# A change to a kernel

A Trainium2 kernel in raw Bass for eight cores. Each change is traced through the code before it is run; then its result is given, and at the end why.

## The inputs

From the reference program:

~~~python
D_MODEL = 1024
BATCH = 1
SEQ = 1024
DEPTH = 1
FOURIER_GROUPS = 8
FOURIER_GROUP_DIM = 128
FOURIER_WIDTH = FOURIER_GROUPS * FOURIER_GROUP_DIM
ATTN_HEAD_DIM = 64
N_HEADS = D_MODEL // (2 * ATTN_HEAD_DIM)
QK_WIDTH = N_HEADS * 2 * ATTN_HEAD_DIM
V_WIDTH = N_HEADS * 2 * ATTN_HEAD_DIM
IN_WIDTH = FOURIER_WIDTH + 2 * QK_WIDTH + V_WIDTH
N_BRANCHES = 2
D_FF = ((-(-8 * D_MODEL // 3) + 255) // 256) * 256
PLE_DIM = 256
Q_BLOCK = 128
RMS_EPS = 1e-6
kernel_name = "hybrid_fnet_diffattn_encoder_block"
_drawn_inputs = setup_inputs
def setup_inputs(seed: int = 0) -> dict:
    key = jax.random.key(seed)
    ks = jax.random.split(key, 24)
    f32 = jnp.float32
    def w(k, shape, fan_in):
        return jax.random.normal(k, shape, f32) * (fan_in ** -0.5)
    def gain(k, shape):
        return 1.0 + 0.02 * jax.random.normal(k, shape, f32)
    L = DEPTH
    return {
        "x": jax.random.normal(ks[0], (BATCH, SEQ, D_MODEL), f32),
        "p": jax.random.normal(ks[1], (DEPTH, BATCH, SEQ, PLE_DIM), f32),
        "g_mix": gain(ks[2], (L, D_MODEL)),
        "w_in": w(ks[3], (L, D_MODEL, IN_WIDTH), D_MODEL),
        "lambda_q1": 0.1 * jax.random.normal(ks[4], (L, ATTN_HEAD_DIM), f32),
        "lambda_k1": 0.1 * jax.random.normal(ks[5], (L, ATTN_HEAD_DIM), f32),
        "lambda_q2": 0.1 * jax.random.normal(ks[6], (L, ATTN_HEAD_DIM), f32),
        "lambda_k2": 0.1 * jax.random.normal(ks[7], (L, ATTN_HEAD_DIM), f32),
        "g_subln": gain(ks[8], (L, 2 * ATTN_HEAD_DIM)),
        "w_fourier_out": w(ks[9], (L, FOURIER_WIDTH, D_MODEL), FOURIER_WIDTH),
        "w_attn_out": w(ks[10], (L, V_WIDTH, D_MODEL), V_WIDTH),
        "w_branch_gate": w(ks[11], (L, D_MODEL, N_BRANCHES * D_MODEL), D_MODEL),
        "b_branch_gate": 0.02 * jax.random.normal(ks[12], (L, N_BRANCHES * D_MODEL), f32),
        "w_o": w(ks[13], (L, D_MODEL, D_MODEL), D_MODEL),
        "g_ffn": gain(ks[14], (L, D_MODEL)),
        "w_ffn_gate": w(ks[15], (L, D_MODEL, D_FF), D_MODEL),
        "w_ffn_up": w(ks[16], (L, D_MODEL, D_FF), D_MODEL),
        "w_ffn_down": w(ks[17], (L, D_FF, D_MODEL), D_FF),
        "g_ple": gain(ks[18], (L, D_MODEL)),
        "w_ple_gate": w(ks[19], (L, D_MODEL, D_MODEL), D_MODEL),
        "w_ple_proj": w(ks[20], (L, PLE_DIM, D_MODEL), PLE_DIM),
        "g_final": gain(ks[21], (D_MODEL,)),
    }
def setup_inputs(seed=0):
    import zlib
    import numpy as np
    out = dict(_drawn_inputs(seed))
    spreads = {}
    factors = {'g_mix': 3.477,
     'lambda_k1': 4.497,
     'lambda_q2': 4.742,
     'g_subln': 6.993,
     'b_branch_gate': 8.0,
     'g_ffn': 4.655,
     'g_ple': 8.0,
     'g_final': 2.75}
    for name, (base, spread) in spreads.items():
        noise = np.random.default_rng([zlib.crc32(name.encode()), seed]).standard_normal(out[name].shape)
        drawn = base * np.exp(spread * noise) if base else spread * noise
        out[name] = __import__('jax').numpy.asarray(drawn.astype(out[name].dtype))
    for name, factor in factors.items():
        out[name] = (out[name] * factor).astype(out[name].dtype)
    return out
~~~

## The kernel

This version passes the check below. Parts that the changes do not touch are left out, as marked.

~~~python
from contextlib import ExitStack
import concourse.bass as bass
from concourse import mybir
F32 = mybir.dt.float32
F32R = mybir.dt.float32r
ALU = mybir.AluOpType
ACT = mybir.ActivationFunctionType
CORES = 8
P = 128
SEQ = 1024
D = 1024
KT = D // P
TT = SEQ // P
HALF = 512
MIRROR = P // 2
GROUPS = 8
HEADS = 8
HD = 64
PAIRS = HEADS // 2
D_FF = 2816
PLE = 256
EPS = 1e-6
LAMBDA_INIT = 0.8 - 0.6
NJ = -(-D_FF // HALF)
FF_WIDTH = [min(HALF, D_FF - HALF * j) for j in range(NJ)]
CHUNK = 1024
HI_SLOTS = 6
RAW_SLOTS = 10
def column_chunks(name, c0, width=HALF):
    per = CHUNK // width
    return [(name, per * q, per, c0, width) for q in range(KT // per)]
def row_chunks(name, first, count):
    return [(name, r, 1, 0, D) for r in range(first, first + count)]
def parts(kind):
    return 4 if kind in "VAO" else 2
def step_weights(s):
    kind, c = s[:2]
    if kind == "PS":
        return [("x", c, 1, 0, D)]
    if kind == "K":
        return column_chunks("w_in", 2 * D + P * c, P) if s[2] == 0 else []
    if kind == "V":
        return column_chunks("w_in", 3 * D + 2 * P * c, 2 * P) if s[2] == 0 else []
    if kind == "D":
        if c >= NJ - 2:
            first, count = {NJ - 2: (4 * c, 2), NJ - 1: (4 * c - 2, 2 + FF_WIDTH[c] // P)}[c]
            return row_chunks("w_ffn_down", first, count) if s[2] == 0 else []
        chunks = row_chunks("w_ffn_down", 4 * c, FF_WIDTH[c] // P)
    elif kind == "PP":
        chunks = row_chunks("w_ple_proj", 0, PLE // P)
    elif kind in ("FG", "FU"):
        chunks = column_chunks({"FG": "w_ffn_gate", "FU": "w_ffn_up"}[kind], HALF * c, FF_WIDTH[c])
    elif kind in COLUMNS:
        name, c0 = COLUMNS[kind]
        chunks = column_chunks(name, c0 + HALF * c)
    else:
        return []
    n = len(chunks) // parts(kind)
    return chunks[n * s[2]:n * (s[2] + 1)]
COLUMNS = {"Q": ("w_in", D), "U": ("w_in", 0), "G": ("w_branch_gate", 0), "F": ("w_fourier_out", 0),
           "A": ("w_attn_out", 0), "O": ("w_o", 0), "PG": ("w_ple_gate", 0)}
FIRST_KEYS = [("K", c, n) for c in range(2) for n in range(2)]
def schedule():
    def unit(kind, c):
        return [(kind, c, n) for n in range(parts(kind))]
    out = FIRST_KEYS + [("PS", t) for t in range(TT - 1)] + [("RT", 0), ("PS", TT - 1)]
    out += [("V", 0, 0), ("AT", 0), ("AT", 1), ("Q", 0, 0), ("Q", 0, 1), ("Q", 1, 0), ("QT", 0), ("Q", 1, 1)]
    out += [("U", 0, 0), ("QT", 1), ("U", 0, 1), ("V", 0, 1), ("U", 1, 0), ("U", 1, 1), ("UT", 0), ("V", 0, 2), ("UT", 1)]
    out += [("G", 0, 0), ("G", 0, 1), ("V", 0, 3), ("CH", 0)]
    out += unit("G", 1) + unit("F", 0) + [("S", 0)] + unit("F", 1)
    for p in range(PAIRS):
        a, b = 2 * p, 2 * p + 1
        if p == 0:
            out += [("T", a, 0), ("S", b), ("T", a, 1)] + unit("G", 2)
        else:
            out += [("V", p, 0), ("T", a, 0), ("S", b), ("T", a, 1), ("V", p, 1), ("V", p, 2)]
        if p < PAIRS - 1:
            out += [("V", p, 3)] if p else []
            out += [("K", a + 2, 0), ("PV", a), ("T", b, 0), ("OS", a), ("K", a + 2, 1), ("ON", a), ("T", b, 1),
                    ("K", b + 2, 0), ("S", a + 2), ("PV", b), ("OS", b), ("K", b + 2, 1), ("ON", b)]
        else:
            out += [("oT", 0), ("V", p, 3), ("A", 0, 0), ("PV", a), ("T", b, 0), ("OS", a), ("A", 0, 1), ("ON", a),
# ... lines 83 to 91 left out
SCHEDULE = schedule()
STEP = {s: i for i, s in enumerate(SCHEDULE)}
STREAM, USER = [], []
FIRST, COUNT = {}, {}
# ... lines 96 to 99 left out
N_CHUNKS = len(STREAM)
STREAM_AT = {j: n for n, j in enumerate(j for j in range(N_CHUNKS) if STREAM[j][0] != "x")}
MERGES = {("A", 0, 3): 0, ("A", 1, 3): 1}
MAKES_CHUNKS = {_s: _after[0][-1] != "T" and _after[0] not in ("CH", "OS", "ON")
                and _after not in MERGES and _second not in MERGES
                for _s, _after, _second in zip(SCHEDULE, SCHEDULE[1:] + [("end",)], SCHEDULE[2:] + [("end",)] * 2)}
TURN = {}
# ... lines 107 to 111 left out
GATES = {("G", 1, 0): 0, ("F", 0, 0): 1, ("A", 1, 1): 2, ("G", 3, 1): 3}
T_AT = {s: n for n, s in enumerate(s for s in SCHEDULE if s[0] == "T")}
K_AT = {s: n for n, s in enumerate(s for s in TURN if s[0] == "K")}
ST_AT = {s: n for n, s in enumerate(s for s in SCHEDULE if s[0] in ("oT", "mT", "x1T", "pT", "gT", "x2T"))}
ST_BANK = {"oT": (2, 3), "mT": (2, 3), "x1T": (0, 1), "pT": (4,), "gT": (6, 7) * 3, "x2T": (6, 7)}
def used_up():
    done, count = {}, 0
    for s in SCHEDULE:
        if s[0] in ("K", "V", "PS"):
            pass
        elif s[:2] == ("D", NJ - 1):
            count += COUNT[(*s[:2], 0)] if s[2] == 1 else 0
        else:
            count += COUNT[s]
        done[s] = count
    return done
USED = used_up()
def last_step(j):
    s = USER[j]
    if s[0] == "K":
        return (*s[:2], 1)
    if s[0] == "V":
        return (*s[:2], 3)
    if s[:2] == ("D", NJ - 1):
        return (*s[:2], 1)
    return s
def freed_by(j):
    s = USER[j]
    if s[0] == "K":
        return "k_done", 2 * s[1] + 2
    if s[0] == "V":
        return "v_done", 4 * s[1] + 4
    if s[0] == "PS":
        return "a_done", s[1] + 1 if s[1] < TT - 1 else TT + 1
    last = last_step(j)
    return "chunk_done", USED[last] - (FIRST[s] + COUNT[s] - 1 - j)
def homes(pool, chunks):
    free = {at: (-1 if step is None else STEP[step], event) for at, step, event in pool}
    out = {}
    for j in chunks:
        at = min(free, key=lambda a: free[a][0])
        out[j] = (at, *free[at])
        free[at] = (STEP[last_step(j)], freed_by(j))
    return out
LAST_S, LAST_V = ("S", HEADS - 1), ("V", PAIRS - 1, 3)
HI_POOL = [(64 + 4 * r, None, None) for r in range(HI_SLOTS)]
RAW_POOL = [(88 + 4 * r, None, None) for r in range(RAW_SLOTS)]
RAW_POOL += [(at, LAST_S, ("score_done", 2 * HEADS)) for at in (184, 188)]
RAW_POOL += [(at, LAST_V, ("v_done", 4 * PAIRS)) for at in (8, 12, 16, 20)]
HI_HOME = homes(HI_POOL, range(N_CHUNKS))
RAW_HOME = homes(RAW_POOL, [j for j in range(N_CHUNKS) if USER[j][0] != "PS"])
def loads(j):
    return sum(RAW_HOME[i][0] == RAW_HOME[j][0] for i in RAW_HOME if i <= j)
def makes_until(s):
    here = STEP[s]
    n = 0
    while n < N_CHUNKS and HI_HOME[n][1] <= here:
        n += 1
    return n
def needed_until(s):
    ahead = SCHEDULE[STEP[s] + 1:STEP[s] + 2]
    return min(makes_until(s), max([0] + [FIRST[a] + COUNT[a] for a in ahead if COUNT[a]]))
def tiles(ap):
    return ap.rearrange("p (f c) -> p f c", c=P)
def encoder_layer(nc, x, xt, p, stream, g_mix, g_cols, lambda_q1, lambda_k1, lambda_q2, lambda_k2, g_subln,
# ... lines 177 to 179 left out
    with ctx:
        arena_bytes = 212736
        ctx.enter_context(nc.sbuf_tensor("arena", [P, arena_bytes // 4], F32))
        base = 16512
        def place(name, at, shape, dt=F32):
            size = 4
            for n in shape[1:]:
                size *= n
            assert at % 32 == 0 and at + size <= arena_bytes, (name, at, size)
            return nc.alloc_sbuf_tensor_at(name, shape, dt, offset=base + at)
        def sem(name):
            return ctx.enter_context(nc.semaphore(name))
        K = 1024
        h_hi = place("h_hi", 0, [P, TT, KT, P], F32R)
        h_lo = place("h_lo", 32 * K, [P, TT, KT, P], F32R)
        w_hi_buf = {at: place(f"w_hi{at}", at * K, [P, CHUNK], F32R) for at, _, _ in HI_POOL}
        w_raw = {at: place(f"w_raw{at}", at * K, [P, CHUNK]) for at, _, _ in RAW_POOL}
        w_lo_buf = {at: place(f"w_lo{at}", at * K, [P, CHUNK], F32R) for at, _, _ in RAW_POOL}
        xt_tiles = [place(f"xt_tile{k}", (144 + 4 * k) * K, [P, SEQ]) for k in range(KT)]
        x_tiles = [place(f"x_tile{t}", (144 + 4 * t) * K, [P, D]) for t in range(TT)]
        xs_lo = [place(f"xs_lo{t}", (144 + 4 * t) * K, [P, D], F32R) for t in range(TT)]
        x_squares = [place(f"x_squares{r}", (128 + 4 * r) * K, [P, D]) for r in range(4)]
        pos_raw = place("pos_raw", 192 * K, [P, TT, P])
        pos_lo = place("pos_lo", 192 * K, [P, TT, P], F32R)
        pos_hi = place("pos_hi", 196 * K, [P, TT, P], F32R)
        q_nat = place("q_nat", 196 * K, [P, D])
        gain_mix = place("gain_mix", 176 * K, [P, D])
        rstd_row = place("rstd_row", 188 * K, [P, SEQ])
        at_hi = place("at_hi", 160 * K, [P, KT, P], F32R)
        at_lo = place("at_lo", 164 * K, [P, KT, P], F32R)
        a_nat = place("a_nat", 172 * K, [P, D])
        u_nat = place("u_nat", 168 * K, [P, D])
        ut = place("ut", 172 * K, [P, GROUPS, P])
        b1_hi = place("b1_hi", 160 * K, [P, GROUPS, P], F32R)
        b2_hi = place("b2_hi", 164 * K, [P, GROUPS, P], F32R)
        b1 = place("b1", 176 * K, [P, GROUPS, P])
        b1_lo = place("b1_lo", 176 * K, [P, GROUPS, P], F32R)
        b2 = place("b2", 196 * K, [P, GROUPS, P])
        b2_lo = place("b2_lo", 196 * K, [P, GROUPS, P], F32R)
        mixed = place("mixed", 168 * K, [P, GROUPS, MIRROR])
        kept = place("kept", 170 * K, [P, GROUPS, MIRROR])
        chan_raw = place("chan_raw", 192 * K, [P, 2, P])
        chan_lo = place("chan_lo", 192 * K, [P, 2, P], F32R)
        chan_hi = place("chan_hi", 193 * K, [P, 2, P], F32R)
        mask = place("mask", 194 * K, [P, MIRROR])
        ft_hi = place("ft_hi", 168 * K, [P, KT, P], F32R)
        ft_lo = place("ft_lo", 172 * K, [P, KT, P], F32R)
        gate_f = place("gate_f", 200 * K, [P, D])
        gate_a = place("gate_a", 196 * K, [P, D])
        gated_f = place("gated_f", 192 * K, [P, D])
        k_hi = [place(f"k_hi{r}", (128 + 8 * r) * K, [P, SEQ], F32R) for r in range(2)]
        k_lo = [place(f"k_lo{r}", (132 + 8 * r) * K, [P, SEQ], F32R) for r in range(2)]
        k_scaled = [place(f"k_scaled{r}", (132 + 8 * r) * K, [P, SEQ]) for r in range(2)]
        v2 = place("v2", 144 * K, [P, TT, 2, 2 * P], F32R)
        probs = [place(f"probs{c}", (160 + 4 * c) * K, [P, SEQ]) for c in range(2)]
        wt_hi = place("wt_hi", 168 * K, [P, TT, P], F32R)
        wt_lo = place("wt_lo", 172 * K, [P, TT, P], F32R)
        distance = place("distance", 176 * K, [P, SEQ])
        q_hi = place("q_hi", 180 * K, [P, HEADS, P], F32R)
        q_lo = place("q_lo", 184 * K, [P, HEADS, P], F32R)
        o_nat = place("o_nat", 200 * K, [P, D])
        ident = place("ident", 204 * K, [P, P])
        sub_gain = place("sub_gain", 204 * K + 512, [P, P])
        lam_rows = place("lam_rows", 205 * K, [P, 4, HD])
        o_part = place("o_part", 205 * K, [P, P])
        o_sum = place("o_sum", 205 * K + 512, [P, P])
        used = [206 * K]
        def column(name, n):
            used[0] += 32 * (-(-n // 8))
            return place(name, used[0] - 32 * (-(-n // 8)), [P, n])
        x_mean, x_rstd, gain_col = column("x_mean", TT), column("x_rstd", TT), column("gain_col", KT)
        row_max, neg_max, exp_sum = column("row_max", 16), column("neg_max", 16), column("exp_sum", 16)
        inv_sum, coef, o_eps = column("inv_sum", HEADS), column("coef", HEADS), column("o_eps", HEADS)
        o_mean, o_rstd = column("o_mean", HEADS), column("o_rstd", HEADS)
        lam_exp, lam_dot, neg_lam = column("lam_exp", 2), column("lam_dot", 2), column("neg_lam", 1)
        q_scale = column("q_scale", HEADS)
        r_mean, r_rstd = column("r_mean", 4), column("r_rstd", 4)
        r_sum, shifted = column("r_sum", 1), column("shifted", TT + HEADS + 3)
        neg_half, eps_col = column("neg_half", 1), column("eps_col", 1)
        x_own = place("x_own", 128 * K, [P, D])
        gain_ffn = place("gain_ffn", 132 * K, [P, D])
        gain_ple = place("gain_ple", 136 * K, [P, D])
        gain_final = place("gain_final", 140 * K, [P, D])
        p_raw = place("p_raw", 180 * K, [P, PLE])
        pt_hi = place("pt_hi", 181 * K, [P, PLE // P, P], F32R)
        pt_lo = place("pt_lo", 182 * K, [P, PLE // P, P], F32R)
        xg = place("xg", 4 * K, [P, D])
        silu = [place(f"silu{r}", (24 + 2 * r) * K, [P, HALF]) for r in range(2)]
        gu = [place(f"gu{r}", (28 + 2 * r) * K, [P, HALF]) for r in range(2)]
        gt_hi = [place(f"gt_hi{r}", (36 + 2 * r) * K, [P, 4, P], F32R) for r in range(2)]
        gt_lo = [place(f"gt_lo{r}", (40 + 2 * r) * K, [P, 4, P], F32R) for r in range(2)]
        ot_hi = place("ot_hi", 36 * K, [P, KT, P], F32R)
        ot_lo = place("ot_lo", 40 * K, [P, KT, P], F32R)
        mt_hi = place("mt_hi", 24 * K, [P, KT, P], F32R)
        mt_lo = place("mt_lo", 28 * K, [P, KT, P], F32R)
        x1t_hi = place("x1t_hi", 44 * K, [P, KT, P], F32R)
        x1t_lo = place("x1t_lo", 48 * K, [P, KT, P], F32R)
        gated_a = place("gated_a", 52 * K, [P, D])
        merged = place("merged", 56 * K, [P, D])
        x1 = place("x1", 60 * K, [P, D])
        x2 = place("x2", 148 * K, [P, D])
        x2t_hi = place("x2t_hi", 152 * K, [P, KT, P], F32R)
        x2t_lo = place("x2t_lo", 156 * K, [P, KT, P], F32R)
        ple = place("ple", 160 * K, [P, D])
        x3 = place("x3", 164 * K, [P, D])
        junk = place("junk", 168 * K, [P, D])
        x3g = place("x3g", 172 * K, [P, D])
        y = place("y", 176 * K, [P, D])
        banks = ctx.enter_context(nc.psum_tensor("banks", [P, 8, HALF], F32))
        def bank(i, lo=0, hi=HALF):
            return banks[:, i, lo:hi]
        def half(n):
            return slice(n * HALF, (n + 1) * HALF)
        own = (slice(0, HD), slice(HD, P))
        x_in = [sem(f"x_in{t}") for t in range(TT)]
        xt_in = [sem(f"xt_in{k}") for k in range(KT)]
        gain_in, col_in, ident_ld, pos_ld = sem("gain_in"), sem("col_in"), sem("ident_ld"), sem("pos_ld")
        lam_in, q_scale_ld, sub_in = sem("lam_in"), sem("q_scale_ld"), sem("sub_in")
        distance_ld, chan_ld, late_in = sem("distance_ld"), sem("chan_ld"), sem("late_in")
        bias_in = [sem(f"bias_in{n}") for n in range(2)]
        raw_in = {at: sem(f"raw_in{at}") for at in w_raw}
        w_hi, w_lo, chunk_done = sem("w_hi"), sem("w_lo"), sem("chunk_done")
        x_sq, x_inv = sem("x_sq"), sem("x_inv")
        pool_ready, shift_done = sem("pool_ready"), sem("shift_done")
        n_hi, n_lo, rstd_turned, rstd_ready = sem("n_hi"), sem("n_lo"), sem("rstd_turned"), sem("rstd_ready")
        pos_hid, pos_lod = sem("pos_hid"), sem("pos_lod")
        a_done, a_copied = sem("a_done"), sem("a_copied")
        k_done, v_done, turn_read = sem("k_done"), sem("v_done"), sem("turn_read")
        k_scaleds, k_his, k_los, v_his = sem("k_scaleds"), sem("k_his"), sem("k_los"), sem("v_his")
        q_tp, q_his, q_los = sem("q_tp"), sem("q_his"), sem("q_los")
        lam_dots, lam_exped, lam_ready, sub_ready = sem("lam_dots"), sem("lam_exped"), sem("lam_ready"), sem("sub_ready")
        score_done, biased, max_ready, exped = sem("score_done"), sem("biased"), sem("max_ready"), sem("exped")
        inv_done, coef_done, diff_done = sem("inv_done"), sem("coef_done"), sem("diff_done")
        t_done, t_his, t_los = sem("t_done"), sem("t_his"), sem("t_los")
        pv_done, o_parted, o_summed = sem("pv_done"), sem("o_parted"), sem("o_summed")
        o_sq, o_inv, o_done = sem("o_sq"), sem("o_inv"), sem("o_done")
        at_done, at_hid, at_lod = sem("at_done"), sem("at_hid"), sem("at_lod")
        chan_hid, chan_lod, ut_done, ut_copied = sem("chan_hid"), sem("chan_lod"), sem("ut_done"), sem("ut_copied")
        fold_step, b_done, b_hid = sem("fold_step"), sem("b_done"), sem("b_hid")
        b1_lod, b2_lod = sem("b1_lod"), sem("b2_lod")
        ch_done, ft_hid, ft_lod = sem("ch_done"), sem("ft_hid"), sem("ft_lod")
        st_done, st_his, st_los = sem("st_done"), sem("st_his"), sem("st_los")
        sig_done, gated, m_done, xg_done = sem("sig_done"), sem("gated"), sem("m_done"), sem("xg_done")
        x_added, r_sq, r_summed, r_inv = sem("x_added"), sem("r_sq"), sem("r_summed"), sem("r_inv")
        silu_done, gu_done, d_half = sem("silu_done"), sem("gu_done"), sem("d_half")
        ple_sig, ple_mul, x3_done, x3g_done = sem("ple_sig"), sem("ple_mul"), sem("x3_done"), sem("x3g_done")
        y_done = [sem(f"y_done{n}") for n in range(2)]
        out_stored = sem("out_stored")
        block = ctx.enter_context(nc.Block())
        def ge(eng, s, value):
            if value > 0:
                eng.wait_ge(s, value)
        def product_done(s):
            kind, c = s[:2]
            if kind == "K":
                return k_done, 2 * c + s[2] + 1
            if kind == "V":
                return v_done, 4 * c + s[2] + 1
            if s == ("D", NJ - 1, 0):
                return d_half, 1
            return chunk_done, USED[s]
        signal = {"k_done": k_done, "v_done": v_done, "a_done": a_done, "chunk_done": chunk_done,
                  "score_done": score_done}
        def key_bank(s):
            return bank(2 + s[2]) if s[1] == 1 else turn_bank(TURN[s])
        gates = (gate_f, gate_a)
        def turn_of(s):
            return TURN.get(s, TURN.get(s[:2]))
        def turn_bank(turn):
            return bank(6 + turn % 2)
        def pair_tiles(ap):
            return ap.rearrange("p (t e) -> p t e", e=2 * P)
        def st_width(s):
            return {"pT": PLE // P, "gT": FF_WIDTH[s[1]] // P if s[0] == "gT" else 0}.get(s[0], 4)
        def st_dst(s):
            kind, n = s
            part = slice(4 * n, 4 * n + 4)
# ... lines 357 to 364 left out
            if kind == "gT":
                return gt_hi[n % 2][:, 0:st_width(s), :], gt_lo[n % 2][:, 0:st_width(s), :]
            return x2t_hi[:, part, :], x2t_lo[:, part, :]
        def st_bank(s):
            return bank(ST_BANK[s[0]][s[1]], 0, P * st_width(s))
        @block.sync
        def _(sp):
            def load_chunk(j):
                at, _, event = RAW_HOME[j]
                if event:
                    sp.wait_ge(signal[event[0]], event[1])
                sp.dma_start(w_raw[at][:], stream[STREAM_AT[j]]).then_inc(raw_in[at], 16)
            def load_bias(n, gate):
                sp.dma_start(gate[:], b_branch_gate[:, n * D:(n + 1) * D].to_broadcast([P, D])).then_inc(bias_in[n], 16)
            def load_late():
                sp.wait_ge(score_done, 2 * HEADS)
                sp.dma_start(x_own[:], x[0]).then_inc(late_in, 16)
                sp.dma_start(gain_ffn[:], g_ffn.to_broadcast([P, D])).then_inc(late_in, 16)
                sp.dma_start(p_raw[:], p).then_inc(late_in, 16)
                sp.dma_start(gain_ple[:], g_ple.to_broadcast([P, D])).then_inc(late_in, 16)
                sp.dma_start(gain_final[:], g_final.rearrange("(a d) -> a d", a=1).to_broadcast([P, D]))\
                    .then_inc(late_in, 16)
            def load_channels():
                sp.wait_ge(a_done, TT + 1)
                sp.dma_start(chan_raw[:], chan_in).then_inc(chan_ld, 16)
                sp.dma_start(mask[:], mask_in).then_inc(chan_ld, 16)
            def load_distance():
                sp.wait_ge(ch_done, 2)
                sp.dma_start(distance[:], distance_in).then_inc(distance_ld, 16)
                load_bias(1, gate_a)
            sp.dma_start(gain_col[:], g_cols).then_inc(col_in, 16)
            keys0, keys1 = FIRST["K", 0, 0], FIRST["K", 1, 0]
            load_chunk(keys0)
            for k in range(KT):
                sp.dma_start(xt_tiles[k][:], xt[k]).then_inc(xt_in[k], 16)
                if k == 0:
                    load_chunk(keys1)
            sp.dma_start(ident[:], ident_in).then_inc(ident_ld, 16)
            for t in range(TT):
                if t == 4:
                    sp.dma_start(pos_raw[:], pos_in).then_inc(pos_ld, 16)
                sp.wait_ge(n_lo, t + 1)
                sp.dma_start(x_tiles[t][:], x[t]).then_inc(x_in[t], 16)
            early = [(STEP["PS", TT - 1], load_channels), (STEP["CH", 0], load_distance), (STEP[LAST_S], load_late)]
            for n, j in enumerate(sorted(set(RAW_HOME) - {keys0, keys1})):
                while early and RAW_HOME[j][1] >= early[0][0]:
                    early.pop(0)[1]()
                load_chunk(j)
                if n == 2:
                    sp.dma_start(gain_mix[:], g_mix.to_broadcast([P, D])).then_inc(gain_in, 16)
                    sp.dma_start(q_scale[:], q_scale_in).then_inc(q_scale_ld, 16)
                    sp.dma_start(sub_gain[:], g_subln.to_broadcast([P, P])).then_inc(sub_in, 16)
                    for r, lam in enumerate((lambda_q1, lambda_k1, lambda_q2, lambda_k2)):
                        sp.dma_start(lam_rows[:, r, :], lam.to_broadcast([P, HD])).then_inc(lam_in, 16)
                    load_bias(0, gate_f)
            for n in range(2):
                sp.wait_ge(y_done[n], 1)
                sp.dma_start(out[:, half(n)], y[:, half(n)]).then_inc(out_stored, 16)
            sp.wait_ge(out_stored, 32)
        @block.gpsimd
        def _(pool):
            shifts = [0]
            def inverse_rms(rstd, mean, eps, done):
                n = shifts[0] = shifts[0] + 1
                nc.gpsimd.tensor_tensor(shifted[:, n - 1:n], mean, eps, ALU.add).then_inc(shift_done, 1)
                pool.wait_ge(shift_done, n)
                nc.gpsimd.tensor_tensor(rstd, shifted[:, n - 1:n], neg_half[:], ALU.pow).then_inc(done, 1)
            nc.gpsimd.memset(neg_half[:], -0.5).then_inc(pool_ready, 1)
            nc.gpsimd.memset(eps_col[:], EPS).then_inc(pool_ready, 1)
            pool.wait_ge(pool_ready, 2)
            for t in range(TT):
                pool.wait_ge(x_sq, t + 1)
                inverse_rms(x_rstd[:, t:t + 1], x_mean[:, t:t + 1], eps_col[:], x_inv)
            pool.wait_ge(sub_in, 16)
            nc.gpsimd.tensor_scalar(sub_gain[:], sub_gain[:], 1.0 - LAMBDA_INIT, None, ALU.mult)\
                .then_inc(sub_ready, 1)
            for s in SCHEDULE:
                kind, c = s[:2]
                if kind == "OS":
                    pool.wait_ge(o_sq, c + 1)
                    inverse_rms(o_rstd[:, c:c + 1], o_mean[:, c:c + 1], o_eps[:, c:c + 1], o_inv)
                elif s == ("UT", 1):
                    pool.wait_ge(chan_hid, 1)
                    nc.gpsimd.tensor_tensor(chan_lo[:], chan_raw[:], chan_hi[:].bitcast(F32), ALU.subtract)\
                        .then_inc(chan_lod, 1)
                elif s in (("x1T", 1), ("x2T", 1)):
                    n = 0 if kind == "x1T" else 1
                    pool.wait_ge(r_sq, n + 1)
                    inverse_rms(r_rstd[:, n:n + 1], r_mean[:, n:n + 1], eps_col[:], r_inv)
            pool.wait_ge(r_sq, 3)
            nc.gpsimd.tensor_tensor(r_sum[:], r_mean[:, 2:3], eps_col[:], ALU.add).then_inc(r_summed, 1)
            pool.wait_ge(r_summed, 1)
            pool.wait_ge(r_sq, 4)
            inverse_rms(r_rstd[:, 2:3], r_mean[:, 3:4], r_sum[:], r_inv)
        @block.scalar
        def _(act):
            made = [0]
            def chunk_hi(j):
                at, _, event = HI_HOME[j]
                if event:
                    act.wait_ge(signal[event[0]], event[1])
                if USER[j][0] == "PS":
                    t = USER[j][1]
                    act.wait_ge(x_inv, t + 1)
                    nc.scalar.activation(w_hi_buf[at][:], x_tiles[t][:], ACT.Copy, scale=x_rstd[:, t:t + 1])\
                        .then_inc(w_hi, 1)
                else:
                    act.wait_ge(raw_in[RAW_HOME[j][0]], 16 * loads(j))
                    nc.scalar.copy(w_hi_buf[at][:], w_raw[RAW_HOME[j][0]][:]).then_inc(w_hi, 1)
            def his_until(n):
                for j in range(made[0], n):
                    chunk_hi(j)
                made[0] = max(made[0], n)
            def square(src, dst, mean, done, width=D):
                nc.scalar.activation(dst, src, ACT.Square, scale=width ** -0.5, accum_out=mean).then_inc(done, 1)
            def square_x(t):
                act.wait_ge(x_in[t], 16)
                square(x_tiles[t][:], x_squares[t % 4][:], x_mean[:, t:t + 1], x_sq)
            def turned_hi(k):
                act.wait_ge(xt_in[k], 16)
                nc.scalar.activation(h_hi[:, :, k, :], xt_tiles[k][:].rearrange("p (t n) -> p t n", n=P), ACT.Copy,
                                     scale=gain_col[:, k:k + 1]).then_inc(n_hi, 1)
            def keys_hi(s):
                c, part = s[1], half(s[2])
                act.wait_ge(turn_read, TURN[s] + 1)
                nc.scalar.copy(k_hi[c % 2][:, part], k_scaled[c % 2][:, part]).then_inc(k_his, 1)
# ... lines 491 to 589 left out
                    act.wait_ge(r_inv, 2)
                    nc.scalar.activation(ple[:, half(c)], bank(2 + c), ACT.Sigmoid, scale=r_rstd[:, 1:2])\
                        .then_inc(ple_sig, 1)
                his_until(makes_until(s) if MAKES_CHUNKS[s] else needed_until(s))
            for n in range(2):
                act.wait_ge(x3_done, n + 1)
                square(x3[:, half(n)], junk[:, half(n)], r_mean[:, 2 + n:3 + n], r_sq)
            act.wait_ge(r_inv, 3)
            act.wait_ge(x3g_done, 1)
            nc.scalar.activation(y[:, half(0)], x3g[:, half(0)], ACT.Copy, scale=r_rstd[:, 2:3]).then_inc(y_done[0], 1)
        @block.vector
        def _(dve):
            made = [0]
            def lo_part(dst, src, hi):
                return nc.vector.tensor_tensor(dst, src, hi.bitcast(F32), ALU.subtract)
            def chunk_lo(j):
                hi = w_hi_buf[HI_HOME[j][0]][:]
                dve.wait_ge(w_hi, j + 1)
                if USER[j][0] == "PS":
                    t = USER[j][1]
                    nc.vector.scalar_tensor_tensor(xs_lo[t][:], x_tiles[t][:], x_rstd[:, t:t + 1], hi.bitcast(F32),
                                                   ALU.mult, ALU.subtract).then_inc(w_lo, 1)
                else:
                    at = RAW_HOME[j][0]
                    lo_part(w_lo_buf[at][:], w_raw[at][:], hi).then_inc(w_lo, 1)
            def los_until(n):
                for j in range(made[0], n):
                    chunk_lo(j)
                made[0] = max(made[0], n)
            def turned_lo(k):
                dve.wait_ge(n_hi, k + 1)
                nc.vector.scalar_tensor_tensor(h_lo[:, :, k, :], xt_tiles[k][:].rearrange("p (t n) -> p t n", n=P),
                                               gain_col[:, k:k + 1], h_hi[:, :, k, :].bitcast(F32),
                                               ALU.mult, ALU.subtract).then_inc(n_lo, 1)
            def keys_scaled(s):
                c, part = s[1], half(s[2])
                dve.wait_ge(*product_done(s))
                nc.vector.tensor_tensor(k_scaled[c % 2][:, part], key_bank(s), rstd_row[:, part], ALU.mult)\
                    .then_inc(turn_read, 1)
            def keys_lo(s):
                c, part = s[1], half(s[2])
                dve.wait_ge(k_his, K_AT[s] + 1)
                lo_part(k_lo[c % 2][:, part], k_scaled[c % 2][:, part], k_hi[c % 2][:, part]).then_inc(k_los, 1)
            def queries(c):
                dve.wait_ge(q_scale_ld, 16)
                dve.wait_ge(chunk_done, USED["Q", c, 1])
                nc.vector.scalar_tensor_tensor(
                    tiles(q_nat[:, half(c)]), tiles(turn_bank(TURN["Q", c])), x_rstd[:, 0:1],
                    q_scale[:, 4 * c:4 * c + 4].unsqueeze(2).broadcast_to([P, 4, P]), ALU.mult, ALU.mult)\
                    .then_inc(turn_read, 1)
            def query_los(c):
                dve.wait_ge(q_his, c + 1)
                heads = slice(4 * c, 4 * c + 4)
                lo_part(q_lo[:, heads, :], tiles(bank(4 + c)), q_hi[:, heads, :]).then_inc(q_los, 1)
            los_until(1)
            dve.wait_ge(col_in, 16)
            for k in range(KT):
                turned_lo(k)
                if k == 0:
                    los_until(2)
            dve.wait_ge(pos_hid, 1)
            lo_part(pos_lo[:], pos_raw[:], pos_hi[:]).then_inc(pos_lod, 1)
            los_until(7)
            def diff(h):
                sum0, sum1 = exp_sum[:, 2 * h:2 * h + 1], exp_sum[:, 2 * h + 1:2 * h + 2]
                col = slice(h, h + 1)
                dve.wait_ge(exped, 2 * h + 2)
                nc.vector.reciprocal(inv_sum[:, col], sum1).then_inc(inv_done, 1)
                nc.vector.scalar_tensor_tensor(o_eps[:, col], sum0, EPS, sum0, ALU.mult, ALU.mult)
                dve.wait_ge(inv_done, h + 1)
                nc.vector.scalar_tensor_tensor(coef[:, col], sum0, neg_lam[:], inv_sum[:, col], ALU.mult, ALU.mult)\
                    .then_inc(coef_done, 1)
                dve.wait_ge(coef_done, h + 1)
                nc.vector.scalar_tensor_tensor(probs[0][:], probs[1][:], coef[:, col], probs[0][:],
                                               ALU.mult, ALU.add).then_inc(diff_done, 1)
            def fold():
                cos, sin = ut[:, :, 0:MIRROR], ut[:, :, MIRROR:P]
                m = mask[:].unsqueeze(1).broadcast_to([P, GROUPS, MIRROR])
                nc.vector.tensor_tensor(b2[:, :, MIRROR:P], sin, m, ALU.mult).then_inc(fold_step, 1)
                nc.vector.tensor_tensor(mixed[:], cos, m, ALU.mult).then_inc(fold_step, 1)
                nc.vector.tensor_copy(b1[:, :, 0:MIRROR], cos)
                dve.wait_ge(fold_step, 2)
                nc.vector.tensor_tensor(kept[:], sin, b2[:, :, MIRROR:P], ALU.subtract).then_inc(fold_step, 1)
                dve.wait_ge(fold_step, 3)
                nc.vector.tensor_tensor(b1[:, :, MIRROR:P], mixed[:], kept[:], ALU.add).then_inc(b_done, 1)
                nc.vector.tensor_scalar(b2[:, :, 0:MIRROR], b2[:, :, MIRROR:P], -1.0, None, ALU.mult)\
                    .then_inc(b_done, 1)
            for s in SCHEDULE:
                kind, c = s[:2]
                if kind == "K" and c >= 2:
                    keys_scaled(s)
                elif kind == "RT":
                    dve.wait_ge(rstd_ready, 2)
                    for keys in FIRST_KEYS:
                        keys_scaled(keys)
                elif s == ("PS", TT - 1):
                    for keys in FIRST_KEYS:
                        keys_lo(keys)
                    dve.wait_ge(gain_in, 16)
                    dve.wait_ge(a_done, TT + 1)
                    for n in range(2):
                        nc.vector.tensor_tensor(a_nat[:, half(n)], bank(4 + n), gain_mix[:, half(n)], ALU.mult)\
                            .then_inc(a_copied, 1)
                elif kind == "Q" and s[2] == 1:
                    queries(c)
                elif s == ("G", 0, 0):
                    for n, (src, hi, lo, done) in enumerate(((b1, b1_hi, b1_lo, b1_lod), (b2, b2_hi, b2_lo, b2_lod))):
                        dve.wait_ge(b_hid, n + 1)
                        lo_part(lo[:], src[:], hi[:]).then_inc(done, 1)
# ... lines 699 to 823 left out
            nc.vector.tensor_scalar(y[:, half(1)], x3g[:, half(1)], r_rstd[:, 2:3], None, ALU.mult).then_inc(y_done[1], 1)
        @block.tensor
        def _(pe):
            def passes(out_ap, a_hi, a_lo, b_hi, b_lo, first, last):
                for q, (a, b) in enumerate(((a_hi, b_hi), (a_hi, b_lo), (a_lo, b_hi))):
                    ins = nc.tensor.matmul(out_ap, a, b, start=first and q == 0, stop=last and q == 2)
                return ins
            def chunk(j, width):
                pe.wait_ge(w_hi, j + 1)
                pe.wait_ge(w_lo, j + 1)
                lo = xs_lo[USER[j][1]] if USER[j][0] == "PS" else w_lo_buf[RAW_HOME[j][0]]
                return [b[:].rearrange("p (k n) -> p k n", n=width) for b in (w_hi_buf[HI_HOME[j][0]], lo)]
            def columns(s, out_ap, a_hi, a_lo, width=HALF):
                per = CHUNK // width
                for q in range(COUNT[s]):
                    hi, lo = chunk(FIRST[s] + q, width)
                    for i in range(per):
                        k = per * (COUNT[s] * s[2] + q) + i
                        ins = passes(out_ap, a_hi[:, k, :], a_lo[:, k, :], hi[:, i, :], lo[:, i, :],
                                     k == 0, k == KT - 1)
                    ins.then_inc(chunk_done, 1)
            def transposes(out_bank, src, n, done):
                for f in range(n):
                    ins = nc.tensor.transpose(bank(out_bank, f * P, (f + 1) * P), src[:, f * P:(f + 1) * P], ident[:])
                ins.then_inc(done, 1)
            own_hi, own_lo = h_hi[:, 0, :, :], h_lo[:, 0, :, :]
            def turn_starts(s):
                if s[0] in "KV" or s[2] == 0:
                    ge(pe, turn_read, turn_of(s) - 1)
            def keys(s):
                c, n = s[1:]
                hi, lo = chunk(FIRST["K", c, 0], P)
                toks = slice(4 * n, 4 * n + 4)
                for k in range(KT):
                    ins = passes(tiles(turn_bank(TURN[s])), hi[:, k, :], lo[:, k, :], h_hi[:, toks, k, :],
                                 h_lo[:, toks, k, :], k == 0, k == KT - 1)
                ins.then_inc(k_done, 1)
            def first_keys():
                weights = [[b[:].rearrange("p (k n) -> p k n", n=P) for b in
                            (w_hi_buf[HI_HOME[j][0]], w_lo_buf[RAW_HOME[j][0]])]
                           for j in (FIRST["K", 0, 0], FIRST["K", 1, 0])]
                for k in range(KT):
                    pe.wait_ge(n_hi, k + 1)
                    for part, rows in ((0, h_hi), (1, h_hi), (0, h_lo)):
                        if part == 0 and rows is h_lo:
                            pe.wait_ge(n_lo, k + 1)
                        for s in FIRST_KEYS:
                            c, n = s[1:]
                            if k == 0 and n == 0 and rows is h_hi:
                                pe.wait_ge(w_lo if part else w_hi, FIRST["K", c, 0] + 1)
                            ins = nc.tensor.matmul(tiles(key_bank(s)), weights[c][part][:, k, :],
                                                   rows[:, 4 * n:4 * n + 4, k, :], start=k == 0 and part == 0 and rows is h_hi,
                                                   stop=k == KT - 1 and rows is h_lo)
                            if k == KT - 1 and rows is h_lo:
                                ins.then_inc(k_done, 1)
            def position_sums(t):
                pe.wait_ge(pos_lod, 1)
                hi, lo = chunk(FIRST["PS", t], D)
                for n in range(2):
                    ins = passes(bank(4 + n), pos_hi[:, t, :], pos_lo[:, t, :], hi[:, 0, half(n)], lo[:, 0, half(n)],
                                 t == 0, t == TT - 1)
                    if t == TT - 1 or n == 1:
                        ins.then_inc(a_done, 1)
            def rstd_turns():
                pe.wait_ge(ident_ld, 16)
                pe.wait_ge(x_inv, TT)
                for t in range(TT):
                    ins = nc.tensor.transpose(bank(t // 4, t % 4 * P, (t % 4 + 1) * P),
                                              x_rstd[:, t:t + 1].broadcast_to([P, P]), ident[:])
                    if t % 4 == 3:
                        ins.then_inc(rstd_turned, 1)
            first_keys()
            for s in SCHEDULE:
                kind, c = s[:2]
                if s in FIRST_KEYS:
                    continue
                if turn_of(s) is not None:
                    turn_starts(s)
                if kind == "K":
                    keys(s)
                elif kind == "RT":
                    rstd_turns()
                elif kind == "PS":
                    position_sums(c)
                elif kind == "V":
                    parts = [chunk(FIRST[kind, c, 0] + q, 2 * P) for q in range(2)]
                    for i in range(2):
                        t = 2 * s[2] + i
                        for k in range(KT):
                            hi, lo = parts[k // 4]
                            ins = passes(turn_bank(TURN[s])[:, 2 * P * i:2 * P * (i + 1)], h_hi[:, t, k, :],
                                         h_lo[:, t, k, :], hi[:, k % 4, :], lo[:, k % 4, :], k == 0, k == KT - 1)
                    ins.then_inc(v_done, 1)
                elif kind == "AT":
                    pe.wait_ge(a_copied, c + 1)
                    pe.wait_ge(rstd_ready, 2)
                    transposes(c, a_nat[:, half(c)], 4, at_done)
                elif kind == "U":
                    pe.wait_ge(at_lod, 2)
                    columns(s, turn_bank(TURN["U", c]), at_hi, at_lo)
                elif kind == "Q":
                    columns(s, turn_bank(TURN["Q", c]), own_hi, own_lo)
                elif kind == "QT":
                    pe.wait_ge(turn_read, TURN["Q", c] + 1)
                    pe.wait_ge(a_copied, 2)
                    transposes(4 + c, q_nat[:, half(c)], 4, q_tp)
                elif kind == "UT":
                    pe.wait_ge(turn_read, TURN["U", c] + 1)
                    transposes(2 + c, u_nat[:, half(c)], 4, ut_done)
                elif kind == "G":
                    columns(s, turn_bank(TURN["G", c]), own_hi, own_lo)
                elif kind == "CH":
                    pe.wait_ge(b1_lod, 1)
                    pe.wait_ge(b2_lod, 1)
                    pe.wait_ge(chan_lod, 1)
                    for n in range(2):
                        groups = slice(4 * n, 4 * n + 4)
                        for trig, (hi, lo) in enumerate(((b1_hi, b1_lo), (b2_hi, b2_lo))):
                            ins = passes(tiles(bank(n)), chan_hi[:, trig, :], chan_lo[:, trig, :], hi[:, groups, :],
                                         lo[:, groups, :], trig == 0, trig == 1)
                        ins.then_inc(ch_done, 1)
                elif kind == "F":
                    pe.wait_ge(ft_lod, 2)
                    columns(s, turn_bank(TURN["F", c]), ft_hi, ft_lo)
                elif kind == "S":
                    if c == 0:
# ... lines 950 to 955 left out
                    for n in range(2):
                        for m, (q, part) in enumerate(((q_hi, 0), (q_hi, 1), (q_lo, 0))):
                            for i, rows in enumerate(own):
                                ins = nc.tensor.matmul(bank(2 * i + n), q[rows, c, :], keys_of[part][rows, half(n)],
                                                       start=m == 0, stop=m == 2)
                                if n == 1 and m == 2:
# ... lines 962 to 967 left out
                elif kind == "PV":
# ... lines 969 to 972 left out
                    for k in range(TT):
                        wide = [(tiles(bank(5, 0, 2 * P)), wt_hi[:, k, :], v2[:, k, :, e])]
                        narrow = [(bank(5, 0, P), wt_lo[:, k, :], v2[:, k, 0, e])]
                        for q, (dst, w, v) in enumerate(narrow + wide if k == TT - 1 else wide + narrow):
                            ins = nc.tensor.matmul(dst, w, v, start=k == q == 0, stop=k == TT - 1 and q == 1)
                    ins.then_inc(pv_done, 1)
                elif kind == "A":
# ... lines 980 to 1053 left out
VECTORS = ["g_mix", "lambda_q1", "lambda_k1", "lambda_q2", "lambda_k2", "g_subln", "b_branch_gate",
           "g_ffn", "g_ple", "g_final"]
def core_tokens(c):
    near = [MIRROR * c + i for i in range(MIRROR)]
    return near + [SEQ - k if k else SEQ // 2 for k in near]
def token_order(c):
    mine = core_tokens(c)
    return mine + [t for t in range(SEQ) if t not in set(mine)]
# ... lines 1062 to 1078 left out
def kernel(**inputs):
# ... lines 1080 to 1099 left out
    args = [nc.dram_tensor(n, a.shape, _mybir.dt.from_np(a.dtype), kind="ExternalInput").ap()
            for n, a in maps[0].items()]
    args.append(nc.dram_tensor("out_0_dram", (P, D), _mybir.dt.float32, kind="ExternalOutput").ap())
# ... lines 1103 to 1109 left out
~~~

## The check

Each version is built for the chip and then run in the instruction-level simulator with its race detector on. The run must end, and the outputs must be finite and agree with the reference within bounds. A version can fail by a data race, a semaphore race, a deadlock, NaN or inf, wrong values, a read of memory that it has not written, or a refusal by the build. The simulator fills memory that was never written with NaN and refuses most reads of bytes that still belong to an earlier tile. The race detector takes semaphore waits and drains, with what follows from them, as order. Queue order serves between TensorE's matmuls and transposes, except in the row-tile case below; on another engine it does not order a compute instruction's write after an earlier compute instruction's read, whatever the distance. It also counts as data races, when nothing orders them, two engines on one PSUM bank and 32-partition quadrant, reads included; two matmuls from different row tiles of one tiling mode into one bank and quadrant; and two Pool instructions in which different Q7 cores both read or both write the same 16 partitions, the cores being counted from each operand's start partition. A wait on an engine's compute instruction covers its earlier compute instructions. Most reads of SBUF or PSUM bytes last written under another tensor's name are refused, padding included.

## Change 1, to the kernel above

~~~diff
--- before.py
+++ after.py
@@ -25,6 +25,7 @@
 FF_WIDTH = [min(HALF, D_FF - HALF * j) for j in range(NJ)]
 CHUNK = 1024
 HI_SLOTS = 6
+IDLE_TURNS = 28
 RAW_SLOTS = 10
 def column_chunks(name, c0, width=HALF):
     per = CHUNK // width
@@ -238,6 +239,7 @@
         q_hi = place("q_hi", 180 * K, [P, HEADS, P], F32R)
         q_lo = place("q_lo", 184 * K, [P, HEADS, P], F32R)
         o_nat = place("o_nat", 200 * K, [P, D])
+        zeros = place("zeros", 200 * K, [P, HALF], F32R)
         ident = place("ident", 204 * K, [P, P])
         sub_gain = place("sub_gain", 204 * K + 512, [P, P])
         lam_rows = place("lam_rows", 205 * K, [P, 4, HD])
@@ -299,6 +301,7 @@
         bias_in = [sem(f"bias_in{n}") for n in range(2)]
         raw_in = {at: sem(f"raw_in{at}") for at in w_raw}
         w_hi, w_lo, chunk_done = sem("w_hi"), sem("w_lo"), sem("chunk_done")
+        zeros_set = sem("zeros_set")
         x_sq, x_inv = sem("x_sq"), sem("x_inv")
         pool_ready, shift_done = sem("pool_ready"), sem("shift_done")
         n_hi, n_lo, rstd_turned, rstd_ready = sem("n_hi"), sem("n_lo"), sem("rstd_turned"), sem("rstd_ready")
@@ -416,6 +419,7 @@
                     sp.dma_start(sub_gain[:], g_subln.to_broadcast([P, P])).then_inc(sub_in, 16)
                     for r, lam in enumerate((lambda_q1, lambda_k1, lambda_q2, lambda_k2)):
                         sp.dma_start(lam_rows[:, r, :], lam.to_broadcast([P, HD])).then_inc(lam_in, 16)
+                    sp.wait_ge(k_done, 4)
                     load_bias(0, gate_f)
             for n in range(2):
                 sp.wait_ge(y_done[n], 1)
@@ -641,6 +645,7 @@
                 dve.wait_ge(q_his, c + 1)
                 heads = slice(4 * c, 4 * c + 4)
                 lo_part(q_lo[:, heads, :], tiles(bank(4 + c)), q_hi[:, heads, :]).then_inc(q_los, 1)
+            nc.vector.memset(zeros[:].bitcast(F32), 0.0).then_inc(zeros_set, 1)
             los_until(1)
             dve.wait_ge(col_in, 16)
             for k in range(KT):
@@ -892,6 +897,9 @@
                                               x_rstd[:, t:t + 1].broadcast_to([P, P]), ident[:])
                     if t % 4 == 3:
                         ins.then_inc(rstd_turned, 1)
+            pe.wait_ge(zeros_set, 1)
+            for _ in range(IDLE_TURNS):
+                nc.tensor.matmul(bank(0), zeros[:, 0:P], zeros[:], start=True, stop=True)
             first_keys()
             for s in SCHEDULE:
                 kind, c = s[:2]
~~~

### Trace

1. The hunks in order:
 - `IDLE_TURNS = 28`, a Python constant.
 - `zeros` at 200 K, [128, 512] F32R, 2048 bytes per partition.
 - A new semaphore, `zeros_set`.
 - `sp.wait_ge(k_done, 4)` before `load_bias(0, gate_f)`.
 - A VectorE memset of `zeros` through `bitcast(F32)`, incrementing `zeros_set` by 1.
 - A TensorE wait on `zeros_set` and 28 matmuls into `bank(0)` before `first_keys()`.

2. Placement. 200 K = 204800, and 204800 + 2048 = 206848, below 212736; 204800 is a multiple of 32. The range overlaps `gate_f` and `o_nat`, both at 200 K. `gate_a`, `b2` and `q_nat` end at 200 K, and `ident` starts at 204 K. Only `gate_f` and `o_nat` remain to be ordered. The arena does not grow.

3. First write against first read. The memset is VectorE's first printed instruction and waits for nothing. It covers all 512 columns on 128 partitions under the name `zeros`. `pe.wait_ge(zeros_set, 1)` stands before the first matmul, which reads `zeros[:, 0:P]` and `zeros[:]`. Both ranges are written, under the same name. `zeros_set` has one increment and one wait, so no other increment can meet it.

4. Can the `gate_f` DMA overwrite `zeros` while matmuls still read it? The first keys increment `k_done` once per member of `FIRST_KEYS`: (0,0), (0,1), (1,0), (1,1), all at k = 7 on the `h_lo` pass. The value 4 is therefore reached at the fourth such matmul. TensorE's matmuls complete in program order by the Trainium skill's TensorE page, so all 28 idle matmuls are complete by then. The memset precedes them through `zeros_set`. The DMA is ordered after both. `o_nat` belongs to head outputs, much later than the gate products; its writers are left out, but they come after first-key work in the schedule.

5. Does the new SP wait close a cycle? SP has already issued both key chunks, all eight `xt` loads and all eight `x` loads. The last `x` load followed `sp.wait_ge(n_lo, 8)`. For `n_lo` to be 8, VectorE must have seen `n_hi` reach 8. `los_until(1)` came before `turned_lo(0)`, and `los_until(2)` came after it, so `w_lo` is at least 2, and `w_hi` with it. These are exactly the waits of `first_keys`: `w_hi` and `w_lo` at the two key chunks, `n_hi` to 8, `n_lo` to 8. All are already met when SP reaches the new line. TensorE's only other wait is on the unconditional memset. The value 4 must come, without a later load. The load loop's next chunks are merely delayed.

6. Could the loads before the new wait block for the first time? For n = 0, 1, 2 they take free raw slots out of the ten in `RAW_POOL` with event None. Nothing changes there.

7. PSUM. Each idle matmul has K = 128, M = 128, N = 512, so it writes 2048 bytes, the whole of bank 0. `start=True` overwrites each time. The first keys use `key_bank`: banks 2 and 3 for c = 1, and 6 or 7 for c = 0. They are untouched, and so are their `has_written` bits, since the clear covers only the written bank. The first later use of bank 0 is `rstd_turns`, with t = 0..3 into its four 128-column parts. That is TensorE after TensorE in queue order, and the readers wait on `rstd_turned`. The printed code has no other engine on bank 0 before that; part of ScalarE's program is left out. The transposes overwrite all 512 columns, so no idle result survives.

8. Idle matmuls 1, 14 and 28 are identical: same tile, same bank, full rows, no different row tiles. No increment hangs on them, so the counts of `k_done` and `rstd_turned` stay as before.

9. Operand rules. Memset is legal on VectorE in SBUF, the start is 4-byte aligned, and 0.0 has the same bits in both dtypes. The other printed F32R matmul operands are written through an F32R view, whereas this one is written through an F32 view. Does the build object to an F32R operand whose producer wrote F32? The Trainium skill does not say, and no printed line settles it. The value is exact, so no numeric harm follows. A refusal by the builder remains the one open risk.

10. Weighing. The SBUF reuse, SP wait and PSUM bank are each closed by a printed line. The riskiest new access is the `gate_f` load over `zeros`, closed by `sp.wait_ge(k_done, 4)` with in-order matmul completion. No race, cycle or wrong value follows. The forecast is a pass, with a build refusal of the F32-written operand as the main alternative.

Verdict before the run: it passes the check (chance of passing: 62 in 100).

### Result

The version passed the check. It also gave the right result on a Trainium2 chip.

## Why change 1 passed

A near version failed with a data race:

~~~text
RaceCondition: Single-core race (core 0)
WRITE(gate_f_142) without proper synchronization with prior op READ(zeros_160) which is PE instruction #28, but this WRITE is only synchronized with PE instructions through #0. The current op is SDMA packets on HWDGE queue of SP (qSPDynamicHW) engines 0,1,2,3,4,5,6,7,8,9,10,11,12,13,14,15 (#31 on engine 0).
Prior Instruction I-2313 :  PE Matmult out=[dt.float32@banks_set:[[4096, 128], [1, 512]]] in=[dt.float32r@zeros_160_set:[[512, 128], [1, 512]], dt.float32r@zeros_160_set:[[512, 128], [1, 128]]] start_tensor_calc=True stop_tensor_calc=True tile_size=(128, 128) tile_position=(0, 0) 
[cut]
~~~

From that version to this one:

~~~diff
--- before.py
+++ after.py
@@ -420,4 +420,5 @@
                     for r, lam in enumerate((lambda_q1, lambda_k1, lambda_q2, lambda_k2)):
                         sp.dma_start(lam_rows[:, r, :], lam.to_broadcast([P, HD])).then_inc(lam_in, 16)
+                    sp.wait_ge(k_done, 4)
                     load_bias(0, gate_f)
             for n in range(2):
~~~

The weak place is the reuse of bytes 200 K to 202 K. `zeros` is read by the idle matmuls there, and the SP-queue load of `gate_f` writes over it. `sp.wait_ge(k_done, 4)` before `load_bias(0, gate_f)` orders the two. `k_done` reaches 4 only when the fourth last-pass matmul of `first_keys()` has incremented it. TensorE matmuls complete in program order (the Trainium skill's TensorE page), and the check counts a wait on an engine's compute instruction as covering its earlier compute instructions, so all 28 idle matmuls are behind that wait.

The near version differs by that one line. Its message names the pair: the write to `gate_f_142` by SDMA on SP's queue against a read of `zeros_160` by PE instruction #28, with the write synchronized with PE only "through #0". SP's earlier wait `sp.wait_ge(n_lo, t + 1)` leads back to VectorE and ScalarE work on `xt`, none of which depends on a matmul.

The wait closes no cycle: `first_keys()` needs the two key chunks, `n_hi` and `n_lo` up to 8 and `zeros_set`, and SP issued every load behind them earlier.

The trace in hindsight. The forecast was right. Step 4 decided it: the load over `zeros` waits for `k_done` 4, and the idle matmuls complete before that. Step 5 correctly found no cycle. Step 2's statement that only `gate_f` and `o_nat` remain to be ordered holds for the printed placements: everything placed at 196 K ends at 200 K, and `ident` starts at 204 K. The pass settles step 9's doubt for this case: the build and the simulator accept the F32R operand `zeros` written by a VectorE memset through an F32 view, and the chip run gave the right result. Step 4 on `o_nat` and step 7 on bank 0 rested partly on left-out lines.

To carry over. When a new scratch buffer shares bytes with a buffer that an early DMA fills, check that the DMA's queue waits, directly or through other engines' waits, on an increment of the scratch's last reader or of a later compute instruction on that reader's engine, and that this increment does not depend on a later load from the same queue.
